# A change to a kernel

A Trainium2 kernel in Tile. Each change is traced through the code before it is run; then its result is given, and at the end why.

## The inputs

From the reference program:

~~~python
D_MODEL = 1024
BATCH = 1
SEQ = 512
DEPTH = 2
GRID_W = 64
CTX_LEN = 256
N_MIXERS = 4
QBLOCK = 128
ROPE_BASE = 10000.0
LN_EPS = 1e-5
RMS_EPS = 1e-6
NEG_INF = -1e30
DEEPNORM_ALPHA = (2.0 * DEPTH) ** 0.25
DEEPNORM_BETA = (8.0 * DEPTH) ** -0.25
MLA_HEADS = 16
MLA_NOPE_DIM = 64
MLA_ROPE_DIM = 32
MLA_V_DIM = 64
MLA_Q_LORA = 384
MLA_KV_LORA = 256
NA_HEADS = 16
NA_HEAD_DIM = 64
NA_ROWS = 8
NA_COLS = 16
NA_QCOLS = 16
NA_KCOLS = 32
DIFF_HEADS = 8
DIFF_HEAD_DIM = 64
SWA_HEADS = 16
SWA_KV_HEADS = 4
SWA_HEAD_DIM = 64
SWA_WINDOW = 128
FFN_HIDDEN = 2816
FFN_CONV = 3
kernel_name = 'hybrid_diffusion_prefix_trunk'
~~~

The reference program's inputs, by name, type and shape:

~~~text
x: float32 [1, 512, 1024]
c: float32 [1, 1024]
ctx: float32 [1, 256, 1024]
c_ctx: float32 [1024]
ada_w: float32 [2, 1024, 6144]
ada_b: float32 [2, 6144]
ln1_g: float32 [2, 1024]
ln1_b: float32 [2, 1024]
ln2_g: float32 [2, 1024]
ln2_b: float32 [2, 1024]
ffn_w_in: float32 [2, 1024, 5632]
ffn_conv_w: float32 [2, 3, 5632]
ffn_conv_b: float32 [2, 5632]
ffn_w_out: float32 [2, 2816, 1024]
mla_w_in: float32 [1, 1024, 672]
mla_q_norm: float32 [1, 384]
mla_kv_norm: float32 [1, 256]
mla_w_qb: float32 [1, 384, 1536]
mla_w_kvb: float32 [1, 256, 2048]
mla_w_o: float32 [1, 1024, 1024]
na_w_qkv: float32 [1, 1024, 3072]
na_rpb: float32 [1, 16, 15, 31]
na_w_o: float32 [1, 1024, 1024]
diff_w_qkv: float32 [0, 1024, 3072]
diff_lambda: float32 [0, 4, 64]
diff_subln: float32 [0, 128]
diff_w_o: float32 [0, 1024, 1024]
swa_w_qkv: float32 [0, 1024, 1536]
swa_sinks: float32 [0, 16]
swa_w_o: float32 [0, 1024, 1024]
~~~

## The kernel

This version passes the check below.

~~~python
from contextlib import ExitStack
import concourse.bass as bass
import concourse.tile as tile
from concourse import mybir
from concourse.masks import make_identity
from concourse._compat import with_exitstack
F32 = mybir.dt.float32
F32R = mybir.dt.float32r
AF = mybir.ActivationFunctionType
ALU = mybir.AluOpType
AX = mybir.AxisListType
PSUM = bass.MemoryType.PSUM
DRAM = bass.MemoryType.DRAM
D = 1024
S = 512
C = 256
T = S + C
NH = 16
KD = D // 128
FC = 22
ALPHA = 4.0 ** 0.25
LN_EPS = 1e-5
RMS_EPS = 1e-6
MLA_SCALE = 96.0 ** -0.5
NA_SCALE = 64.0 ** -0.5
GEOM = (0, 1, 1, 2)
BAND = (0, 64, 192, 256)
NVK = ((0, 1), (6, 7), (7, 8), (2, 3))
RPB = 15 * 31
PAD = 32
def f(ap):
    return ap.bitcast(F32)
def chunks(ap, k):
    return ap.rearrange("p (k n) -> p k n", k=k)
@with_exitstack
def trunk(ctx, tc, x, cx, cc, ada_w, ada_b, vec, ln1_g, ln1_b, ln2_g, ln2_b, w_in, w_out, m_in, m_qb,
          m_kvb, m_o, n_qkv, n_rpb, n_o, cs, kcs, msk, out, tap=None):
    nc = tc.nc
    tap = tap or (lambda *a: None)
    def pool(name, bufs=1, side=None, space=None):
        kw = {}
        if side:
            kw["side"] = side
        if space is not None:
            kw["space"] = space
        es = ExitStack()
        p = es.enter_context(tc.tile_pool(name=name, bufs=bufs, **kw))
        return p, es.close
    const, _c0 = pool("const")
    ctx.callback(_c0)
    dram, _c1 = pool("scr", space=DRAM)
    ctx.callback(_c1)
    small, _c2 = pool("small", bufs=4)
    ctx.callback(_c2)
    rawp, _c3 = pool("rawp")
    ctx.callback(_c3)
    vt = const.tile([128, vec.shape[1]], F32, name="vt")
    cct = const.tile([128, KD, 2], F32, name="cct")
    nc.sync.dma_start(cct, cc)
    nc.sync.dma_start(vt, vec)
    ident = const.tile([128, 128], F32, name="ident")
    make_identity(nc, ident)
    sil = const.tile([128, KD, 32], F32, name="sil")
    nc.vector.memset(sil, 0.0)
    nc.scalar.activation(sil[:, :, 0:2], cct, AF.Silu)
    mhalf = const.tile([128, 1], F32, name="mhalf")
    nc.vector.memset(mhalf, -0.5)
    fmp = const.tile([128, 2, 3, 2, 16], F32, name="fmp")
    comb = const.tile([128, 3, 2, 2, 8], F32, name="comb")
    QN, KN, LNV, CW, CB = 0, 3, 5, 5 + 64, 5 + 64 + 264
    def lnv(layer, which):
        return vt[:, LNV + (layer * 4 + which) * 8:LNV + (layer * 4 + which) * 8 + 8]
    gates = dram.tile([2, 2, 2, D], F32, name="gates")
    resid = dram.tile([3, T, D], F32, name="resid")
    rp = dram.tile([NH * RPB + 2 * PAD], F32, name="rp")
    zrow = const.tile([1, PAD], F32, name="zrow")
    nc.vector.memset(zrow, 0.0)
    def load(src, n=2048):
        raw = rawp.tile([128, 2048], F32, name="raw", tag="raw", bufs=2)
        last_load[0] = nc.sync.dma_start(raw[:, :n], src).ins
        return raw
    last_load = [None]
    def unit(src, n=2048, p=None, tag="w", bufs=3, eng="p", size=None):
        raw = load(src, n)
        p = p or stream
        hi = p.tile([128, size or 2048], F32R, name=tag + "h", tag=tag + "h", bufs=bufs)
        lo = p.tile([128, size or 2048], F32R, name=tag + "l", tag=tag + "l", bufs=bufs)
        for a in range(0, n, 1024):
            b = min(a + 1024, n)
            nc.scalar.copy(hi[:, a:b], raw[:, a:b])
        for i, a in enumerate(range(0, n, 512)):
            b = min(a + 512, n)
            e = nc.gpsimd if eng == "p" or (eng == "m" and i % 3 == 0) else nc.vector
            e.tensor_tensor(lo[:, a:b], raw[:, a:b], f(hi[:, a:b]), op=ALU.subtract)
        return hi, lo
    def mm3(ps, ah, al, bh, bl, start, stop):
        nc.tensor.matmul(ps, ah, bh, start=start, stop=False)
        nc.tensor.matmul(ps, ah, bl, start=False, stop=False)
        nc.tensor.matmul(ps, al, bh, start=False, stop=stop)
    ada_sb = {}
    def ada_begin(layer, g):
        sb = adap.tile([128, 512], F32, name="adasb", tag="adasb", bufs=1)
        src = bass.AP(tensor=ada_b.tensor, offset=ada_b.offset + (layer * 3 + g) * 2048,
                      ap=[[512, 4], [0, 32], [1, 512]])
        nc.sync.dma_start(sb, src)
        ada_sb[layer, g] = sb
    def ada_rows(layer, g, k0, k1, psp):
        sb = ada_sb[layer, g]
        ps = psp.tile([128, 512], F32, name="adaps", tag="pj", bufs=1)
        for k in range(k0, k1):
            raw = load(ada_w[layer, g, k])
            for j in range(4):
                nc.tensor.matmul(ps[32 * j:32 * j + 32, :], sil[:, k, :], raw[:, 512 * j:512 * j + 512],
                                 start=(k == k0), stop=(k == k1 - 1), tile_position=(0, 32 * j),
                                 skip_group_check=True)
        nc.vector.tensor_tensor(sb, ps, sb, op=ALU.add)
    def ada_end(layer, g, psp):
        sb = ada_sb[layer, g]
        tr = psp.tile([128, 4, 128], F32, name="adatr", tag="pj", bufs=1)
        for i in range(4):
            nc.tensor.transpose(tr[:, i, :], sb[:, 128 * i:128 * i + 128], ident)
        for s in range(2):
            nc.vector.tensor_copy(fmp[:, layer, g, s, :].rearrange("p (j i) -> p j i", j=4),
                                  tr.rearrange("p i (j r) -> p j i r", r=32)[:, :, :, s])
        for s in range(2):
            for j in range(2):
                p = 32 * (j if g == 1 else j + 2) + s
                if g:
                    nc.sync.dma_start(gates[layer, g - 1, s:s + 1, 512 * j:512 * j + 512], sb[p:p + 1, :])
    def ada_pieces():
        for layer, g in ((0, 1), (0, 2), (1, 0), (1, 1), (1, 2)):
            for k in range(0, KD, 2):
                def piece(layer=layer, g=g, k=k):
                    if k == 0:
                        ada_begin(layer, g)
                    ada_rows(layer, g, k, k + 2, ps1)
                    if k == KD - 2:
                        ada_end(layer, g, ps1)
                yield piece
    def combine(slot, layer, which, sc, sh):
        for s in range(2):
            a1 = small.tile([128, 8], F32, name="a1", tag="a1")
            nc.vector.tensor_scalar(a1, sc[:, s], 1.0, None, op0=ALU.add)
            nc.vector.tensor_tensor(comb[:, slot, s, 0], lnv(layer, which), a1, op=ALU.mult)
            nc.vector.tensor_tensor(a1, lnv(layer, which + 1), a1, op=ALU.mult)
            nc.vector.tensor_tensor(comb[:, slot, s, 1], a1, sh[:, s], op=ALU.add)
    def bcast(p, src, tag):
        t = p.tile([128, D], F32, name="bc_" + tag, tag=tag, bufs=1)
        nc.sync.dma_start(t, src.to_broadcast([128, D]))
        return t
    opool, close_o = pool("o0", side="left")
    o = opool.tile([128, 8, T], F32, name="o")
    cpool, close_c = pool("c0", side="right")
    cqh = cpool.tile([128, 3, T], F32R, name="cqh")
    cql = cpool.tile([128, 3, T], F32R, name="cql")
    ckh = cpool.tile([128, 2, T], F32R, name="ckh")
    ckl = cpool.tile([128, 2, T], F32R, name="ckl")
    kph = cpool.tile([128, T], F32R, name="kph")
    kpl = cpool.tile([128, T], F32R, name="kpl")
    adap, close_ada = pool("adap", side="right")
    p0, close_p0 = pool("p0", side="left")
    psA, close_psA = pool("psA", space=PSUM)
    ah = p0.tile([128, KD, T], F32R, name="ah")
    al = p0.tile([128, KD, T], F32R, name="al")
    ada_begin(0, 0)
    ada_rows(0, 0, 0, KD, psA)
    ada_end(0, 0, psA)
    kct = p0.tile([128, 4, 2, 16], F32, name="kct")
    nc.sync.dma_start(kct, kcs)
    xT = o
    win = []
    def load_x(t):
        xt = p0.tile([128, D], F32, name="xt", tag="xt", bufs=2)
        nc.sync.dma_start(xt, x[t * 128:t * 128 + 128] if t < 4 else cx[(t - 4) * 128:(t - 4) * 128 + 128])
        for hf in range(2):
            tr = psA.tile([128, 4, 128], F32, name="xtr", tag="tr", bufs=2)
            for i in range(4):
                k = hf * 4 + i
                nc.tensor.transpose(tr[:, i, :], xt[:, k * 128:k * 128 + 128], ident)
            nc.scalar.copy(xT[:, hf * 4:hf * 4 + 4, t * 128:t * 128 + 128], tr)
    load_x(0)
    for c0, c1 in ((0, 3), (3, 6), (6, 8)):
        n = (c1 - c0) * 672
        win.append(unit(m_in[:, c0 * 672:c1 * 672], n, p=p0, tag="wi", eng="m"))
    with tc.issue_after(last_load[0]):
        for t in range(1, 6):
            load_x(t)
    sc1 = p0.tile([128, 2, 8], F32, name="sc1")
    nc.vector.tensor_scalar(sc1, fmp[:, 0, 0, :, 8:16], 1.0, None, op0=ALU.add)
    sh1 = fmp[:, 0, 0, :, 0:8]
    for t in range(6):
        s = int(t >= 4)
        tl = slice(t * 128, t * 128 + 128)
        for k in range(KD):
            nc.vector.tensor_scalar(xT[:, k, tl], xT[:, k, tl], sc1[:, s, k:k + 1], sh1[:, s, k:k + 1],
                                    op0=ALU.mult, op1=ALU.add)
        nc.scalar.copy(ah[:, :, tl], xT[:, :, tl])
        nc.gpsimd.tensor_tensor(al[:, :, tl], xT[:, :, tl], f(ah[:, :, tl]), op=ALU.subtract)
        pq = psA.tile([128, 384], F32, name="pq", tag="pq", bufs=2)
        pk = psA.tile([128, 288], F32, name="pk", tag="pk", bufs=2)
        for k in range(KD):
            wh, wl = win[k // 3]
            base = (k % 3) * 672
            st, sp = k == 0, k == KD - 1
            mm3(pq, ah[:, k, tl], al[:, k, tl], wh[:, base:base + 384], wl[:, base:base + 384], st, sp)
            mm3(pk, ah[:, k, tl], al[:, k, tl], wh[:, base + 384:base + 672], wl[:, base + 384:base + 672],
                st, sp)
        junk = p0.tile([128, 384], F32, name="junk", tag="junk", bufs=2)
        ss = small.tile([128, 2], F32, name="ss", tag="ss")
        nc.scalar.activation(junk, pq, AF.Square, accum_out=ss[:, 0:1])
        nc.scalar.activation(junk[:, :256], pk[:, :256], AF.Square, accum_out=ss[:, 1:2])
        nc.gpsimd.tensor_scalar(ss[:, 0:1], ss[:, 0:1], 1.0 / 384, RMS_EPS, op0=ALU.mult, op1=ALU.add)
        nc.gpsimd.tensor_scalar(ss[:, 1:2], ss[:, 1:2], 1.0 / 256, RMS_EPS, op0=ALU.mult, op1=ALU.add)
        nc.gpsimd.tensor_tensor(ss, ss, mhalf.to_broadcast([128, 2]), op=ALU.pow)
        nt = p0.tile([128, 5, 128], F32, name="nt", tag="nt", bufs=2)
        nc.scalar.activation(nt[:, 0:3], pq, AF.Copy, scale=ss[:, 0:1])
        nc.scalar.activation(nt[:, 3:5], pk[:, :256], AF.Copy, scale=ss[:, 1:2])
        ke = p0.tile([128, 4, 32], F32, name="ke", tag="ke", bufs=2)
        if t < 4:
            x1, x2 = pk[:, 256:272], pk[:, 272:288]
            co, si = kct[:, t, 0], kct[:, t, 1]
            kw = p0.tile([128, 4, 16], F32, name="kw", tag="kw", bufs=2)
            nc.vector.tensor_tensor(kw[:, 0], x1, co, op=ALU.mult)
            nc.vector.tensor_tensor(kw[:, 1], x2, si, op=ALU.mult)
            nc.vector.tensor_tensor(kw[:, 2], x2, co, op=ALU.mult)
            nc.vector.tensor_tensor(kw[:, 3], x1, si, op=ALU.mult)
            for i in range(4):
                nc.gpsimd.tensor_tensor(ke[:, i, 0:16], kw[:, 0], kw[:, 1], op=ALU.subtract)
                nc.gpsimd.tensor_tensor(ke[:, i, 16:32], kw[:, 2], kw[:, 3], op=ALU.add)
        else:
            nc.gpsimd.memset(ke, 0.0)
            nc.vector.tensor_copy(ke[:, 0], pk[:, 256:288])
            nc.vector.tensor_copy(ke[:, 2], pk[:, 256:288])
        t1 = psA.tile([128, 4, 128], F32, name="t1", tag="tr", bufs=2)
        t2 = psA.tile([128, 4, 128], F32, name="t2", tag="tr", bufs=2)
        for i in range(5):
            nc.tensor.transpose((t1 if i < 3 else t2)[:, i % 3, :], nt[:, i], ident)
        nc.tensor.transpose(t2[:, 2, :], ke.rearrange("p a b -> p (a b)"), ident)
        for i in range(5):
            ps = (t1 if i < 3 else t2)[:, i % 3, :]
            g = vt[:, (QN + i if i < 3 else KN + i - 3):(QN + i if i < 3 else KN + i - 3) + 1]
            dh, dl = (cqh[:, i, tl], cql[:, i, tl]) if i < 3 else (ckh[:, i - 3, tl], ckl[:, i - 3, tl])
            nc.scalar.activation(dh, ps, AF.Copy, scale=g)
            nc.vector.scalar_tensor_tensor(dl, ps, g, f(dh), op0=ALU.mult, op1=ALU.subtract)
        nc.scalar.copy(kph[:, tl], t2[:, 2, :])
        nc.vector.tensor_tensor(kpl[:, tl], t2[:, 2, :], f(kph[:, tl]), op=ALU.subtract)
    tap("cqh", cqh)
    tap("ckh", ckh)
    close_p0()
    close_psA()
    p1, close_p1 = pool("p1", side="left")
    ps1, close_ps1 = pool("ps1", space=PSUM)
    cst = p1.tile([128, 2, S], F32, name="cst")
    nc.sync.dma_start(cst, cs)
    kt = [[[p1.tile([128, T], F32R, name=f"k{par}{b}{n}") for n in "hl"] for par in range(2)] for b in range(2)]
    for b in range(2):
        for par, rows in ((0, slice(64, 128)), (1, slice(0, 64))):
            nc.gpsimd.tensor_copy(kt[b][par][0][rows], f(kph[rows]))
            nc.vector.tensor_copy(kt[b][par][1][rows], f(kpl[rows]))
    vts, qs, es, pts, wkv, wqb, raws = {}, {}, {}, {}, {}, {}, {}
    def w_load(g, which):
        src = m_kvb if which == "k" else m_qb
        for part in range(2 if which == "k" else 3):
            raw = p1.tile([128, 512], F32, name="wr", tag="wr", bufs=3)
            nc.sync.dma_start(raw, src[g, :, part * 512:part * 512 + 512])
            raws[g, which, part] = raw
    def w_split(g, which, part, eng=None):
        n = 1024 if which == "k" else 1536
        if part == 0:
            d = wkv if which == "k" else wqb
            d[g] = [p1.tile([128, n], F32R, name="w" + which + i, tag="w" + which + i, bufs=1) for i in "hl"]
        hi, lo = (wkv if which == "k" else wqb)[g]
        sl = slice(part * 512, part * 512 + 512)
        raw = raws[g, which, part]
        nc.scalar.copy(hi[:, sl], raw)
        (eng or nc.gpsimd).tensor_tensor(lo[:, sl], raw, f(hi[:, sl]), op=ALU.subtract)
    def v_tile(g, t, tag="pj"):
        kvh, kvl = wkv[g]
        tl = slice(t * 128, t * 128 + 128)
        ps = ps1.tile([128, 4, 64], F32, name="vps", tag=tag, bufs=2 if tag == "tr" else 1)
        for c in range(2):
            b = c * 512 + 256
            mm3(ps, ckh[:, c, tl], ckl[:, c, tl], kvh[:, b:b + 256], kvl[:, b:b + 256], c == 0, c == 1)
        v = p1.tile([128, 4, 128], F32R, name="v", tag="v", bufs=9)
        nc.scalar.copy(v[:, :, 0:64], ps)
        nc.vector.tensor_tensor(v[:, :, 64:128], ps, f(v[:, :, 0:64]), op=ALU.subtract)
        vts[g, t] = v
    def k_part(hp, part, tag="pj"):
        a, n = ((0, 512), (512, 256))[part]
        kvh, kvl = wkv[hp // 2]
        ps = ps1.tile([128, 512], F32, name="kps", tag=tag, bufs=2 if tag == "tr" else 1)
        for c in range(2):
            b = c * 512 + (hp % 2) * 128
            mm3(ps[:, :n], kvh[:, b:b + 128], kvl[:, b:b + 128], ckh[:, c, a:a + n], ckl[:, c, a:a + n],
                c == 0, c == 1)
        sides = ((0, slice(0, 64)), (1, slice(64, 128)))
        for par, rows in sides:
            nc.scalar.copy(kt[hp % 2][par][0][rows, a:a + n], ps[rows, :n])
        for par, rows in sides:
            kh, kl = kt[hp % 2][par]
            nc.vector.tensor_tensor(kl[rows, a:a + n], ps[rows, :n], f(kh[rows, a:a + n]), op=ALU.subtract)
    def q_part(h, part, tag="pj"):
        a, n = ((0, 512), (512, 256))[part]
        qwh, qwl = wqb[h // 4]
        if part == 0:
            qs[h] = [p1.tile([128, m], F32R, name=nm, tag=nm, bufs=2)
                     for nm, m in (("rh", S), ("rl", S), ("qh", T), ("ql", T))]
        rh, rl, qh, ql = qs[h]
        ps = ps1.tile([128, 512], F32, name="qps", tag=tag, bufs=2 if tag == "tr" else 1)
        for c in range(3):
            b = (c * 4 + h % 4) * 128
            mm3(ps[:, :n], qwh[:, b:b + 128], qwl[:, b:b + 128], cqh[:, c, a:a + n], cql[:, c, a:a + n],
                c == 0, c == 2)
        nc.scalar.activation(qh[:, a:a + n], ps[:, :n], AF.Copy, scale=MLA_SCALE)
        if part == 0:
            rt = p1.tile([128, S], F32, name="rt", tag="rt", bufs=1)
            nc.vector.tensor_tensor(rt, ps, cst[:, h % 2], op=ALU.mult)
            nc.scalar.copy(rh, rt)
            nc.gpsimd.tensor_tensor(rl, rt, f(rh), op=ALU.subtract)
        nc.vector.scalar_tensor_tensor(ql[:, a:a + n], ps[:, :n], MLA_SCALE, f(qh[:, a:a + n]), op0=ALU.mult,
                                       op1=ALU.subtract)
    def score(h, qg, i):
        rh, rl, qh, ql = qs[h]
        kh, kl = kt[h // 2 % 2][h % 2]
        n = T if qg < 2 else C
        tl = slice(qg * 256 + i * 128, qg * 256 + i * 128 + 128)
        ps = ps1.tile([128, 1024], F32, name="sc", tag="sc", bufs=2)
        if qg < 2:
            mm3(ps[:, 0:512], rh[:, tl], rl[:, tl], kh[:, 0:512], kl[:, 0:512], True, True)
        mm3(ps[:, n - 256:n], qh[:, tl], ql[:, tl], kh[:, 512:768], kl[:, 512:768], True, True)
        st = small.tile([128, 4], F32, name="st", tag="st", bufs=8)
        nc.vector.tensor_reduce(st[:, 0:1], ps[:, :n], axis=AX.X, op=ALU.max, negate=True)
        es[h, qg, i] = [p1.tile([128, T], F32, name="e", tag="e", bufs=4), st, ps, n]
    def expo(h, qg, i):
        e, st, ps, n = es[h, qg, i]
        nc.scalar.activation(e[:, :n], ps[:, :n], AF.Exp, bias=st[:, 0:1], scale=1.0, accum_out=st[:, 1:2])
    def unit_sum(h, qg, i):
        e, st, ps, n = es[h, qg, i]
        nc.vector.reciprocal(st[:, 2:3], st[:, 1:2])
        nc.gpsimd.tensor_scalar(e[:, :n], e[:, :n], st[:, 2:3], 1.0, op0=ALU.mult, op1=ALU.mult)
    def tran(h, qg, u):
        tr = ps1.tile([128, 2, 256], F32, name="ptr", tag="tr", bufs=2)
        for kk in range(2):
            for i in range(2):
                b = (u * 2 + kk) * 128
                nc.tensor.transpose(tr[:, kk, i * 128:i * 128 + 128], es[h, qg, i][0][:, b:b + 128], ident)
        ph = p1.tile([128, 2, 256], F32R, name="ph", tag="ph", bufs=4)
        pl = p1.tile([128, 2, 256], F32R, name="pl", tag="pl", bufs=4)
        pts[h, qg, u] = ph, pl, tr
    def tran_hi(h, qg, u):
        ph, pl, tr = pts[h, qg, u]
        nc.scalar.copy(ph, tr)
    def tran_lo(h, qg, u):
        ph, pl, tr = pts[h, qg, u]
        nc.vector.tensor_tensor(pl, tr, f(ph), op=ALU.subtract)
    pvs = {}
    def pval(h, qg, u):
        kp = 3 if qg < 2 else 1
        if u == 0:
            pvs[h, qg] = ps1.tile([128, 256], F32, name="pv", tag="pv", bufs=1)
        pv = pvs[h, qg]
        ph, pl, _ = pts[h, qg, u]
        for j, pt in ((0, ph), (1, pl)):
            for kk in range(2):
                t = u * 2 + kk if qg < 2 else 4 + kk
                nc.tensor.matmul(pv, vts[h // 4, t][:, h % 4, :], pt[:, kk], start=(u == 0 and j == 0 and kk == 0),
                                 stop=(u == kp - 1 and j == 1 and kk == 1))
    def pout(h, qg):
        pv = pvs[h, qg]
        rows = slice(64 * (h % 2), 64 * (h % 2) + 64)
        other = slice(64 * (1 - h % 2), 64 * (1 - h % 2) + 64)
        ot = p1.tile([128, 256], F32, name="ot", tag="ot", bufs=2)
        nc.scalar.copy(ot[rows], pv[other])
        nc.vector.tensor_tensor(o[rows, h // 2, qg * 256:qg * 256 + 256], pv[rows], ot[rows], op=ALU.add)
    pieces = ada_pieces()
    ada = lambda: next(pieces)()
    def fills(h, qg):
        g, r, n = h // 4, h % 4, h + 1
        q0 = lambda: q_part(n, 0)
        q1 = lambda: q_part(n, 1)
        k0 = lambda: k_part(n // 2, 0)
        k1 = lambda: k_part(n // 2, 1)
        v = lambda t, gg=g: (lambda: v_tile(gg, t))
        wl = lambda w: (lambda: w_load(g + 1, w))
        ws = lambda w, p: (lambda: w_split(g + 1, w, p))
        F = {(0, 0): ([v(3), v(4)], [v(5), q0]), (0, 1): ([q1], [ada]), (0, 2): ([], [ada]),
             (1, 0): ([q0], [q1]), (1, 1): ([k0], [k1]), (1, 2): ([wl("k"), ada], [ws("k", 0)]),
             (2, 0): ([q0, ws("k", 1)], [q1, wl("q")]), (2, 1): ([v(0, g + 1), ws("q", 0)], [ada, ws("q", 1)]),
             (2, 2): ([v(1, g + 1)], [ws("q", 2)]),
             (3, 0): ([q0], [q1]), (3, 1): ([k0], [k1]), (3, 2): ([v(2, g + 1)], [ada])}[r, qg]
        if g == 3:
            last = {(1, 2): ([ada], []), (2, 0): ([q0], [q1]), (2, 1): ([], [ada]), (2, 2): ([], []),
                    (3, 0): ([], []), (3, 1): ([], []), (3, 2): ([], [ada])}
            F = last.get((r, qg), F)
        return F
    w_load(0, "k")
    w_load(0, "q")
    man = tc.manual_schedule()
    man.__enter__()
    w_split(0, "k", 0, nc.vector)
    w_split(0, "k", 1, nc.vector)
    for part in range(3):
        w_split(0, "q", part, nc.vector)
    k_part(0, 0, "tr")
    k_part(0, 1, "pj")
    q_part(0, 0, "tr")
    q_part(0, 1, "tr")
    v_tile(0, 0, "pj")
    v_tile(0, 1, "tr")
    v_tile(0, 2, "pv")
    order = [(h, qg) for h in range(NH) for qg in range(3)]
    for n, cur in enumerate(order + [None]):
        prev = order[n - 1] if n else None
        un = 0 if prev is None else (3 if prev[1] < 2 else 1)
        f1, f2 = fills(*cur) if cur else ([], [])
        if cur:
            score(*cur, 0)
            expo(*cur, 0)
        if prev:
            tran(*prev, 0)
            tran_hi(*prev, 0)
        if cur:
            score(*cur, 1)
        if un > 1:
            tran(*prev, 1)
            tran_hi(*prev, 1)
        if cur:
            expo(*cur, 1)
        if prev:
            tran_lo(*prev, 0)
        if un > 1:
            tran_lo(*prev, 1)
        if cur:
            unit_sum(*cur, 0)
            unit_sum(*cur, 1)
        for x_ in f1:
            x_()
        if prev:
            pval(*prev, 0)
        if un > 1:
            tran(*prev, 2)
            tran_hi(*prev, 2)
            tran_lo(*prev, 2)
            pval(*prev, 1)
        for x_ in f2:
            x_()
        if un > 1:
            pval(*prev, 2)
        if prev:
            pout(*prev)
    man.__exit__(None, None, None)
    tap("o", o)
    close_p1()
    close_ps1()
    close_ada()
    close_c()
    stream, close_stream = pool("stream", side="right")
    ctx.callback(close_stream)
    for slot, layer, which, pc, ph_ in ((0, 0, 0, 2, 1), (1, 0, 2, 0, 0), (2, 1, 0, 2, 1)):
        src = layer + (slot == 1)
        sc = fmp[:, src, pc, :, 8 * (slot == 1):8 * (slot == 1) + 8]
        sh = fmp[:, src, ph_, :, (0 if slot == 1 else 8):(8 if slot == 1 else 16)]
        combine(slot, layer, which, sc, sh)
    def norm(z):
        st = small.tile([128, 2, 6], F32, name="bn", tag="bn")
        for i in range(2):
            nc.vector.bn_stats(st[:, i], z[:, 512 * i:512 * i + 512])
        mv = small.tile([128, 2], F32, name="mv", tag="mv")
        nc.vector.bn_aggr(mv, st)
        rs = small.tile([128, 1], F32, name="rs", tag="rs")
        nc.gpsimd.tensor_scalar(rs, mv[:, 1:2], LN_EPS, 1.0, op0=ALU.add, op1=ALU.mult)
        nc.gpsimd.tensor_tensor(rs, rs, mhalf, op=ALU.pow)
        nc.vector.tensor_scalar(z, z, mv[:, 0:1], rs, op0=ALU.subtract, op1=ALU.mult)
    def to_features(z, t, s, slot, dh, dl, wp, psp, trtag):
        ft = wp.tile([128, D], F32, name="ft", tag="ut1" if slot == 1 else "ft", bufs=2)
        ft = chunks(ft, KD)
        for hf in range(2):
            tr = psp.tile([128, 4, 128], F32, name="ltr", tag=trtag, bufs=2)
            for i in range(4):
                k = hf * 4 + i
                nc.tensor.transpose(tr[:, i, :], z[:, k * 128:k * 128 + 128], ident)
            for i in range(4):
                k = hf * 4 + i
                nc.scalar.activation(ft[:, k], tr[:, i, :], AF.Identity, bias=comb[:, slot, s, 1, k:k + 1],
                                     scale=comb[:, slot, s, 0, k:k + 1])
        if slot == 1 and t < 4:
            src = ft.rearrange("p k (h n) -> p k h n", h=8)
            dh, dl = (w[:, :, 0:S].rearrange("p k (h t n) -> p t k h n", h=8, t=4)[:, t] for w in (dh, dl))
        else:
            tl = slice(t * 128, t * 128 + 128)
            src, dh, dl = ft, dh[:, :, tl], dl[:, :, tl]
        nc.scalar.copy(dh, src)
        nc.gpsimd.tensor_tensor(dl, src, f(dh), op=ALU.subtract)
    apool, close_a = pool("ap", side="right")
    ctx.callback(close_a)
    def new_a():
        return (apool.tile([128, KD, T], F32R, name="a2h", tag="a2h", bufs=1),
                apool.tile([128, KD, T], F32R, name="a2l", tag="a2l", bufs=1))
    def mixer_out(layer, slot, o, w_o, nt, tiles):
        wp, close_wp = pool(f"wo{layer}", side="left")
        psp, close_ps = pool(f"pswo{layer}", space=PSUM)
        xw = wp.tile([128, 2048], F32R, name="xwh"), wp.tile([128, 2048], F32R, name="xwl")
        us = [unit(w_o[u], eng="m") for u in range(3)]
        raw = load(w_o[3])
        nc.scalar.copy(xw[0], raw)
        nc.vector.tensor_tensor(xw[1], raw, f(xw[0]), op=ALU.subtract)
        us.append(xw)
        g1 = [bcast(wp, gates[layer, 0, s:s + 1], f"g1{s}") for s in range(2 if nt > 4 else 1)]
        dh, dl = new_a()
        for t in range(nt):
            s = int(t >= 4)
            tl = slice(t * 128, t * 128 + 128)
            xt = wp.tile([128, D], F32, name="xr", tag="xr", bufs=2)
            nc.sync.dma_start(xt, tiles(t))
            oh = wp.tile([128, 8, 128], F32R, name="oh", tag="oh", bufs=1)
            ol = wp.tile([128, 8, 128], F32R, name="ol", tag="ol", bufs=1)
            nc.scalar.copy(oh, o[:, :, tl])
            nc.vector.tensor_tensor(ol, o[:, :, tl], f(oh), op=ALU.subtract)
            z = wp.tile([128, D], F32, name="z", tag="z", bufs=2)
            for hf in range(2):
                hs = slice(hf * 512, hf * 512 + 512)
                ps = psp.tile([128, 512], F32, name="yps", tag="y", bufs=4)
                for c in range(8):
                    wh, wl = us[c // 2]
                    b = (c % 2) * 1024 + hf * 512
                    mm3(ps, oh[:, c], ol[:, c], wh[:, b:b + 512], wl[:, b:b + 512], c == 0, c == 7)
                nc.vector.tensor_tensor(z[:, hs], ps, g1[s][:, hs], op=ALU.mult)
                if layer == 0:
                    nc.vector.scalar_tensor_tensor(z[:, hs], xt[:, hs], ALPHA, z[:, hs], op0=ALU.mult,
                                                   op1=ALU.add)
                else:
                    nc.vector.tensor_tensor(z[:, hs], xt[:, hs], z[:, hs], op=ALU.add)
            norm(z)
            to_features(z, t, s, slot, dh, dl, wp, psp, "tr")
            nc.sync.dma_start(resid[layer * 2, tl], z)
        close_wp()
        close_ps()
        return dh, dl
    def ffn(layer, ah, al, nt, out_slot, groups):
        n_tok = nt * 128
        wp, close_wp = pool(f"ff{layer}", side="left")
        psp, close_ps = pool(f"psff{layer}", space=PSUM)
        g2 = [bcast(wp, gates[layer, 1, s:s + 1], f"g2{s}") for s in range(2 if nt > 4 else 1)]
        def affine(g, b, scaled):
            eg, eb = bcast(wp, g, "eg"), bcast(wp, b, "eb")
            if scaled:
                nc.gpsimd.tensor_scalar(eg, eg, ALPHA, 1.0, op0=ALU.mult, op1=ALU.mult)
                nc.gpsimd.tensor_scalar(eb, eb, ALPHA, 1.0, op0=ALU.mult, op1=ALU.mult)
            return eg, eb
        acc = wp.tile([128, nt, D], F32, name="acc")
        hs_, e2 = {}, []
        def up(c):
            wh, wl = unit(w_in[layer, c], eng="m" if c < 3 else "p")
            cw = vt[:, CW + (layer * FC + c) * 6:CW + (layer * FC + c) * 6 + 6]
            cb = vt[:, CB + (layer * FC + c) * 2:CB + (layer * FC + c) * 2 + 2]
            pl = [psp.tile([128, 512], F32, name=f"u{i}", tag=f"u{i}", bufs=2) for i in range(2)]
            segs = [(0, 512, [pl[0], pl[1]])]
            if nt > 4:
                pc = psp.tile([128, 512], F32, name="uc", tag="uc", bufs=2)
                segs.append((512, 256, [pc[:, 0:256], pc[:, 256:512]]))
            ut = [wp.tile([128, D], F32, name=f"ut{i}", tag=f"ut{i}", bufs=2)[:, :n_tok] for i in range(2)]
            for a, n, ps in segs:
                for i in (1, 0):
                    for k in range(KD):
                        b = k * 256 + i * 128
                        mm3(ps[i], wh[:, b:b + 128], wl[:, b:b + 128], ah[:, k, a:a + n], al[:, k, a:a + n],
                            k == 0, k == KD - 1)
                for i in (1, 0):
                    u, p = ut[i][:, a:a + n], ps[i]
                    nc.scalar.activation(u, p, AF.Identity, bias=cb[:, i:i + 1],
                                         scale=cw[:, 3 * i + 1:3 * i + 2])
                    nc.vector.scalar_tensor_tensor(u[:, 1:], p[:, :n - 1], cw[:, 3 * i:3 * i + 1], u[:, 1:],
                                                   op0=ALU.mult, op1=ALU.add)
                    nc.vector.scalar_tensor_tensor(u[:, :n - 1], p[:, 1:], cw[:, 3 * i + 2:3 * i + 3],
                                                   u[:, :n - 1], op0=ALU.mult, op1=ALU.add)
            nc.scalar.activation(ut[1], ut[1], AF.Silu)
            if layer == 0:
                hm = wp.tile([128, n_tok], F32, name="hm", tag="hm", bufs=1)
                nat = [z[:, 0:S].rearrange("p (t r h c) -> p r t h c", t=4, r=2, h=8) for z in ut]
                prm = hm[:, 0:S].rearrange("p (t h r c) -> p r t h c", t=4, r=2, h=8)
                for r in range(2):
                    nc.vector.tensor_tensor(prm[:, r], nat[0][:, r], nat[1][:, r], op=ALU.mult)
                nc.vector.tensor_tensor(hm[:, S:], ut[0][:, S:], ut[1][:, S:], op=ALU.mult)
            else:
                hm = ut[0]
                nc.vector.tensor_tensor(hm, ut[0], ut[1], op=ALU.mult)
            hh = wp.tile([128, n_tok], F32R, name="hh", tag="hh", bufs=4)
            hl = wp.tile([128, n_tok], F32R, name="hl", tag="hl", bufs=4)
            nc.scalar.copy(hh, hm)
            nc.vector.tensor_tensor(hl, hm, f(hh), op=ALU.subtract)
            hs_[c] = hh, hl
        wo = {}
        def fold(t, eg, eb):
            s = int(t >= 4)
            a = acc[:, t]
            rt = wp.tile([128, D], F32, name="rr", tag="rr", bufs=1)
            if layer == 0 and t < 4:
                for r in range(2):
                    for hb in range(8):
                        nc.sync.dma_start(rt[hb * 16 + r * 8:hb * 16 + r * 8 + 8],
                                          resid[0, t * 128 + r * 64 + hb * 8:t * 128 + r * 64 + hb * 8 + 8])
            else:
                nc.sync.dma_start(rt, resid[layer * 2, t * 128:t * 128 + 128])
            nc.gpsimd.tensor_tensor(a, a, g2[s], op=ALU.mult)
            nc.vector.tensor_tensor(rt, rt, eg, op=ALU.mult)
            nc.gpsimd.tensor_tensor(a, a, eb, op=ALU.add)
            nc.gpsimd.tensor_tensor(a, a, rt, op=ALU.add)
        def down(gi):
            c0, c1 = groups[gi]
            last = gi == len(groups) - 1
            ws = {}
            for c in range(c0, c1, 2):
                ws[c] = unit(w_out[layer, c // 2])
            if last:
                a2 = new_a() if out_slot is not None else None
            for t in range(nt):
                s = int(t >= 4)
                tl = slice(t * 128, t * 128 + 128)
                a = acc[:, t]
                for hf in range(2):
                    sl = slice(hf * 512, hf * 512 + 512)
                    ps = psp.tile([128, 512], F32, name="ops", tag="u1" if last and hf else "tr", bufs=2)
                    for c in range(c0, c1):
                        hh, hl = hs_[c]
                        wh, wl = ws[c - (c - c0) % 2]
                        b = ((c - c0) % 2) * 1024 + hf * 512
                        mm3(ps, hh[:, tl], hl[:, tl], wh[:, b:b + 512], wl[:, b:b + 512], c == c0, c == c1 - 1)
                    if gi == 0:
                        nc.scalar.copy(a[:, sl], ps)
                    elif not last:
                        nc.vector.tensor_tensor(a[:, sl], ps, a[:, sl], op=ALU.add)
                    else:
                        nc.vector.tensor_tensor(ps, ps, g2[s][:, sl], op=ALU.mult)
                        nc.vector.tensor_tensor(a[:, sl], ps, a[:, sl], op=ALU.add)
                if last:
                    norm(a)
                    if out_slot is not None:
                        to_features(a, t, s, out_slot, a2[0], a2[1], wp, psp, "u0")
                    if out_slot is None or t < 4:
                        nc.vector.tensor_tensor(a, a, e2[0][0], op=ALU.mult)
                        nc.gpsimd.tensor_tensor(a, a, e2[0][1], op=ALU.add)
                        if out_slot is None:
                            nc.sync.dma_start(out[tl], a)
                        else:
                            for r in range(2):
                                for hb in range(8):
                                    nc.sync.dma_start(
                                        resid[1, t * 128 + r * 64 + hb * 8:t * 128 + r * 64 + hb * 8 + 8],
                                        a[hb * 16 + r * 8:hb * 16 + r * 8 + 8])
            if gi == len(groups) - 2:
                e1 = affine(ln1_g[layer:layer + 1], ln1_b[layer:layer + 1], True)
                for t in range(nt):
                    fold(t, *e1)
                e2.append(affine(ln2_g[layer:layer + 1], ln2_b[layer:layer + 1], out_slot is not None))
            return a2 if last else None
        done = 0
        res = None
        for c in range(FC):
            up(c)
            while done < len(groups) and (groups[done][1] <= c or c == FC - 1):
                res = down(done)
                done += 1
        close_wp()
        close_ps()
        return res
    GR0 = [(i, i + 2) for i in range(0, 18, 2)] + [(18, 22)]
    a2 = mixer_out(0, 0, o, m_o, 6,
                   lambda t: x[t * 128:t * 128 + 128] if t < 4 else cx[(t - 4) * 128:(t - 4) * 128 + 128])
    tap("a2h", a2[0])
    close_o()
    a3 = ffn(0, a2[0], a2[1], 6, 1, GR0)
    tap("a3h", a3[0])
    ah, al = a3
    o1pool, close_o1 = pool("o1", side="left")
    o = o1pool.tile([128, 8, S], F32, name="on")
    p4, close_p4 = pool("p4", side="left")
    ps4, close_ps4 = pool("ps4", space=PSUM)
    nc.sync.dma_start(rp[0:PAD], zrow[0, :])
    nc.sync.dma_start(rp[PAD + NH * RPB:], zrow[0, :])
    nc.sync.dma_start(rp[PAD:PAD + NH * RPB], n_rpb)
    mt = p4.tile([128, 3, 2, 32], F32, name="mt")
    nc.sync.dma_start(mt, msk)
    vb = {}
    def na_v(g, wh, wl):
        for t, a in ((0, 0), (1, 128), (2, 256), (3, 384), (4, S), (5, S + 128)):
            ps = ps4.tile([128, 4, 64], F32, name="vps", tag="pj", bufs=2)
            for k in range(KD):
                mm3(ps, ah[:, k, a:a + 128], al[:, k, a:a + 128], wh[:, k * 256:k * 256 + 256],
                    wl[:, k * 256:k * 256 + 256], k == 0, k == KD - 1)
            v = p4.tile([128, 4, 128], F32R, name="vn", tag="vn", bufs=13)
            nc.scalar.copy(v[:, :, 0:64], ps)
            nc.vector.tensor_tensor(v[:, :, 64:128], ps, f(v[:, :, 0:64]), op=ALU.subtract)
            vb[g, t] = v
        for i in range(3):
            v = p4.tile([128, 4, 128], F32R, name="vn", tag="vn", bufs=13)
            nc.vector.tensor_copy(v[0:64], f(vb[g, i][64:128]))
            nc.scalar.copy(v[64:128], f(vb[g, i + 1][0:64]))
            vb[g, 6 + i] = v
    def na_qk(hp, wh, wl):
        res = []
        q1 = [p4.tile([128, 4, 128], F32R, name=f"q1{i}", tag=f"q1{i}", bufs=1) for i in range(2)]
        q2 = [p4.tile([128, 4, 128], F32R, name=f"q2{i}", tag=f"q2{i}", bufs=1) for i in range(2)]
        kk = [p4.tile([128, T], F32R, name=f"kk{i}", tag=f"kk{i}", bufs=2) for i in range(2)]
        ps = ps4.tile([128, 512], F32, name="qp", tag="pj", bufs=2)
        for k in range(KD):
            mm3(ps, wh[:, k * 256:k * 256 + 128], wl[:, k * 256:k * 256 + 128], ah[:, k, 0:S], al[:, k, 0:S],
                k == 0, k == KD - 1)
        pv = ps.rearrange("p (j n) -> p j n", j=4)
        for i in range(2):
            me, ot = slice(64 * i, 64 * i + 64), slice(64 - 64 * i, 128 - 64 * i)
            qs = p4.tile([128, 4, 128], F32, name="qs", tag="qs", bufs=1)
            nc.vector.tensor_scalar(qs[me], pv[me], NA_SCALE, None, op0=ALU.mult)
            nc.scalar.copy(q1[i][me], qs[me])
            nc.vector.tensor_tensor(q2[i][me], qs[me], f(q1[i][me]), op=ALU.subtract)
            nc.scalar.copy(q1[i][ot], f(q1[i][me]))
            nc.vector.tensor_copy(q2[i][ot], f(q2[i][me]))
        for a, n in ((0, 512), (512, 256)):
            ps = ps4.tile([128, 512], F32, name="kp", tag="pj", bufs=2)
            for k in range(KD):
                b = k * 256 + 128
                mm3(ps[:, :n], wh[:, b:b + 128], wl[:, b:b + 128], ah[:, k, a:a + n], al[:, k, a:a + n],
                    k == 0, k == KD - 1)
            for i in range(2):
                me, ot = slice(64 * i, 64 * i + 64), slice(64 - 64 * i, 128 - 64 * i)
                nc.scalar.copy(kk[i][me, a:a + n], ps[me, :n])
                nc.vector.tensor_tensor(kk[i][ot, a:a + n], ps[me, :n], f(kk[i][me, a:a + n]), op=ALU.subtract)
        return q1, q2, kk
    def na_head(h, qk):
        q1, q2, kk = (z[h % 2] for z in qk)
        br = p4.tile([128, 272], F32, name="br", tag="br", bufs=2)
        for hb in range(2):
            src = bass.AP(tensor=rp.tensor, offset=rp.offset + PAD + (h + 1) * RPB - 7 * 31 - 265 + 1 + 8 * hb,
                          ap=[[31, 8], [1, 8], [1, 265]])
            nc.sync.dma_start(br[64 * hb:64 * hb + 64, 0:265], src)
        bm = p4.tile([128, 3, 256], F32, name="bm", tag="bm", bufs=2)
        for gm in range(3):
            w = br[:, 248 + 8 * gm:]
            src = bass.AP(tensor=w.tensor, offset=w.offset, ap=[w.ap[0], [-8, 4], [-31, 8], [-1, 8]])
            dst = bm[:, gm].rearrange("p (a m c) -> p a m c", a=4, m=8)
            mv = [mt[:, gm, i].rearrange("p (a c) -> p a c", a=4).unsqueeze(2).to_broadcast([128, 4, 8, 8])
                  for i in range(2)]
            nc.gpsimd.tensor_tensor(dst, src, mv[0], op=ALU.mult)
            nc.gpsimd.tensor_tensor(dst, dst, mv[1], op=ALU.add)
        rows = slice(64 * (h % 2), 64 * (h % 2) + 64)
        other = slice(64 - 64 * (h % 2), 128 - 64 * (h % 2))
        for jj in range(2):
            pv = ps4.tile([128, 2, 256], F32, name="pvn", tag="pv", bufs=2)
            for j in (2 * jj, 2 * jj + 1):
                ps = ps4.tile([128, 512], F32, name="scn", tag="sc", bufs=2)
                bd = kk[:, BAND[j]:BAND[j] + 256]
                nc.tensor.matmul(ps[:, 0:256], q1[:, j], bd, start=True, stop=False)
                nc.tensor.matmul(ps[:, 0:256], q2[:, j], bd, start=False, stop=True)
                nc.tensor.matmul(ps[:, 256:512], q1[:, j], kk[:, 512:768], start=True, stop=False)
                nc.tensor.matmul(ps[:, 256:512], q2[:, j], kk[:, 512:768], start=False, stop=True)
                nc.vector.tensor_tensor(ps[:, 0:256], ps[:, 0:256], bm[:, GEOM[j]], op=ALU.add)
                st = small.tile([128, 4], F32, name="st", tag="st", bufs=8)
                nc.vector.tensor_reduce(st[:, 0:1], ps, axis=AX.X, op=ALU.max)
                nc.vector.tensor_scalar(st[:, 1:2], st[:, 0:1], -1.0, None, op0=ALU.mult)
                e = p4.tile([128, 512], F32, name="en", tag="en", bufs=3)
                nc.scalar.activation(e, ps, AF.Exp, bias=st[:, 1:2], scale=1.0, accum_out=st[:, 2:3])
                nc.vector.reciprocal(st[:, 3:4], st[:, 2:3])
                nc.gpsimd.tensor_scalar(e, e, st[:, 3:4], 1.0, op0=ALU.mult, op1=ALU.mult)
                tr = ps4.tile([128, 4, 128], F32, name="trn", tag="tr", bufs=2)
                for i in range(4):
                    nc.tensor.transpose(tr[:, i, :], e[:, i * 128:i * 128 + 128], ident)
                pt = p4.tile([128, 4, 2, 128], F32R, name="pt", tag="pt", bufs=2)
                nc.scalar.copy(pt[:, :, 0], tr)
                nc.vector.tensor_tensor(pt[:, :, 1], tr, f(pt[:, :, 0]), op=ALU.subtract)
                keys = [NVK[j][0], NVK[j][1], 4, 5]
                for i in range(4):
                    nc.tensor.matmul(pv[:, j % 2, :], vb[h // 4, keys[i]][:, h % 4, :], pt[:, i],
                                     start=(i == 0), stop=(i == 3))
            ot = p4.tile([128, 2, 256], F32, name="otn", tag="otn", bufs=1)
            nc.scalar.copy(ot[rows], pv[other])
            nc.vector.tensor_tensor(ot[rows], pv[rows], ot[rows], op=ALU.add)
            dst = o[rows, h // 2, :].rearrange("p (r b c) -> p b r c", r=8, b=8)
            for j in range(2):
                jb = 2 * (2 * jj + j)
                nc.gpsimd.tensor_tensor(dst[:, jb:jb + 2],
                                        ot[rows, j, 0:128].rearrange("p (b r c) -> p b r c", b=2, r=8),
                                        ot[rows, j, 128:256].rearrange("p (b r c) -> p b r c", b=2, r=8),
                                        op=ALU.add)
    for g in range(4):
        wh, wl = unit(n_qkv[3 * g])
        na_v(g, wh, wl)
        for hp in (2 * g, 2 * g + 1):
            wh, wl = unit(n_qkv[3 * g + 1 + hp % 2])
            qk = na_qk(hp, wh, wl)
            for h in (2 * hp, 2 * hp + 1):
                na_head(h, qk)
    tap("on", o)
    close_p4()
    close_ps4()
    a4 = mixer_out(1, 2, o, n_o, 4, lambda t: resid[1, t * 128:t * 128 + 128])
    close_o1()
    ffn(1, a4[0], a4[1], 4, None, GR0)
def layout(i):
    import numpy as np
    g = lambda n: np.asarray(i[n])
    con = np.ascontiguousarray
    col = lambda v: v.reshape(-1, 128).T
    r = {}
    r["x"] = con(g("x").reshape(S, D))
    r["cx"] = con(g("ctx").reshape(C, D))
    r["cc"] = con(np.stack([g("c").reshape(KD, 128).T, g("c_ctx").reshape(KD, 128).T], -1))
    r["ada_w"] = con(g("ada_w").reshape(2, KD, 128, 3, 2048).transpose(0, 3, 1, 2, 4))
    r["ada_b"] = con(g("ada_b"))
    v = [col(g("mla_q_norm")[0]), col(g("mla_kv_norm")[0])]
    for l in range(2):
        v += [col(g(n)[l]) for n in ("ln1_g", "ln1_b", "ln2_g", "ln2_b")]
    for l in range(2):
        v.append(g("ffn_conv_w")[l].reshape(3, 2, FC, 128).transpose(3, 2, 1, 0).reshape(128, -1))
    for l in range(2):
        v.append(g("ffn_conv_b")[l].reshape(2, FC, 128).transpose(2, 1, 0).reshape(128, -1))
    r["vec"] = con(np.concatenate(v, 1))
    for n in ("ln1_g", "ln1_b", "ln2_g", "ln2_b"):
        r[n] = con(g(n))
    r["w_in"] = con(g("ffn_w_in").reshape(2, KD, 128, 2, FC, 128).transpose(0, 4, 2, 1, 3, 5)).reshape(2, FC, 128, 2048)
    r["w_out"] = con(g("ffn_w_out").reshape(2, 11, 2, 128, D).transpose(0, 1, 3, 2, 4)).reshape(2, 11, 128, 2048)
    r["m_in"] = con(g("mla_w_in")[0].reshape(KD, 128, 672).transpose(1, 0, 2)).reshape(128, -1)
    qb = g("mla_w_qb")[0].reshape(3, 128, NH, 96)
    sw = list(range(80, 96)) + list(range(64, 80))
    ev = list(range(96)) + sw
    od = list(range(64, 96)) + sw + list(range(64))
    qb = np.stack([qb[:, :, h][:, :, ev if h % 2 == 0 else od] for h in range(NH)], 2)
    r["m_qb"] = con(qb.reshape(3, 128, 4, 4, 128).transpose(2, 1, 0, 3, 4)).reshape(4, 128, 1536)
    kv = g("mla_w_kvb")[0].reshape(2, 128, 4, 4, 2, 64)
    r["m_kvb"] = con(kv.transpose(2, 1, 0, 4, 3, 5)).reshape(4, 128, 1024)
    r["m_o"] = con(g("mla_w_o")[0].reshape(4, 2, 128, D).transpose(0, 2, 1, 3)).reshape(4, 128, 2048)
    w = g("na_w_qkv")[0].reshape(KD, 128, 3, D)
    us = []
    for u in range(4):
        us.append(w[:, :, 2, 256 * u:256 * u + 256])
        for p in (2 * u, 2 * u + 1):
            us.append(np.concatenate([w[:, :, 0, 128 * p:128 * p + 128], w[:, :, 1, 128 * p:128 * p + 128]], -1))
    r["n_qkv"] = con(np.stack(us).transpose(0, 2, 1, 3)).reshape(12, 128, 2048)
    r["n_rpb"] = con(g("na_rpb").reshape(NH, RPB)[:, ::-1]).reshape(-1)
    r["n_o"] = con(g("na_w_o")[0].reshape(4, 2, 128, D).transpose(0, 2, 1, 3)).reshape(4, 128, 2048)
    t = np.arange(S)
    inv = np.float32(10000.0) ** (-np.arange(8, dtype=np.float32) / 8)
    ang = np.concatenate([(t // 64).astype(np.float32)[:, None] * inv, (t % 64).astype(np.float32)[:, None] * inv], -1)
    co, si = np.cos(ang).astype(np.float32), np.sin(ang).astype(np.float32)
    one = np.ones((64, S), np.float32)
    pe = np.concatenate([co.T, co.T, -si.T, si.T], 0)
    r["cs"] = con(np.stack([np.concatenate([one, pe]), np.concatenate([pe, one])], 1) * np.float32(MLA_SCALE))
    r["kcs"] = con(np.stack([co, si], 1).reshape(4, 128, 2, 16).transpose(1, 0, 2, 3))
    m = np.zeros((128, 3, 2, 32), np.float32)
    for gi, j in enumerate((0, 1, 3)):
        st = min(max(16 * j - 8, 0), 32)
        for p in range(128):
            qc = 16 * j + 8 * (p // 64) + p % 8
            ws = min(max(qc - 8, 0), 48)
            kc = st + np.arange(32)
            ok = (kc >= ws) & (kc < ws + 16)
            m[p, gi, 0] = ok
            m[p, gi, 1] = np.where(ok, 0.0, -1e30)
    r["msk"] = m
    return r
ORDER = ["x", "cx", "cc", "ada_w", "ada_b", "vec", "ln1_g", "ln1_b", "ln2_g", "ln2_b", "w_in", "w_out", "m_in",
         "m_qb", "m_kvb", "m_o", "n_qkv", "n_rpb", "n_o", "cs", "kcs", "msk"]
def kernel(**inputs):
    import numpy as np
    import concourse.bacc as bacc
    from concourse.bass_utils import run_bass_kernel_spmd
    arrays = layout(inputs)
    nc = bacc.Bacc("TRN2", target_bir_lowering=False, num_devices=1)
    args = [nc.dram_tensor(n, arrays[n].shape, mybir.dt.from_np(arrays[n].dtype), kind="ExternalInput").ap()
            for n in ORDER]
    out = nc.dram_tensor("out", (S, D), F32, kind="ExternalOutput").ap()
    with tile.TileContext(nc, schedule_with_timeline_sim=True) as tc:
        trunk(tc, *args, out)
    r = run_bass_kernel_spmd(nc, [{n: arrays[n] for n in ORDER}], core_ids=[0])
    return np.asarray(r.results[0]["out"]).reshape(1, S, D)
~~~

## The check

Each version is built for the chip and then run in the instruction-level simulator with its race detector on. The run must end, and the outputs must be finite and agree with the reference within bounds. A version can fail by a data race, a semaphore race, a deadlock, NaN or inf, wrong values, a read of memory that it has not written, or a refusal by the build. The simulator fills memory that was never written with NaN and refuses most reads of bytes that still belong to an earlier tile. Tile gives a tile its slot at its first write; tiles of one tag take their slots in the order in which the code first writes them, while other ready work may be reordered; a deadlock over slots is found when the kernel is built.

## Change 1, to the kernel above

~~~diff
--- before.py
+++ after.py
@@ -134,9 +134,8 @@
                     if k == 0:
                         ada_begin(layer, g)
                     ada_rows(layer, g, k, k + 2, ps1)
-                    if k == KD - 2:
-                        ada_end(layer, g, ps1)
                 yield piece
+            yield lambda layer=layer, g=g: ada_end(layer, g, ps1)
     def combine(slot, layer, which, sc, sh):
         for s in range(2):
             a1 = small.tile([128, 8], F32, name="a1", tag="a1")
@@ -373,26 +372,26 @@
         nc.scalar.copy(ot[rows], pv[other])
         nc.vector.tensor_tensor(o[rows, h // 2, qg * 256:qg * 256 + 256], pv[rows], ot[rows], op=ALU.add)
     pieces = ada_pieces()
-    ada = lambda: next(pieces)()
+    def ada():
+        x_ = next(pieces, None)
+        if x_:
+            x_()
     def fills(h, qg):
         g, r, n = h // 4, h % 4, h + 1
-        q0 = lambda: q_part(n, 0)
-        q1 = lambda: q_part(n, 1)
-        k0 = lambda: k_part(n // 2, 0)
-        k1 = lambda: k_part(n // 2, 1)
-        v = lambda t, gg=g: (lambda: v_tile(gg, t))
-        wl = lambda w: (lambda: w_load(g + 1, w))
-        ws = lambda w, p: (lambda: w_split(g + 1, w, p))
-        F = {(0, 0): ([v(3), v(4)], [v(5), q0]), (0, 1): ([q1], [ada]), (0, 2): ([], [ada]),
-             (1, 0): ([q0], [q1]), (1, 1): ([k0], [k1]), (1, 2): ([wl("k"), ada], [ws("k", 0)]),
-             (2, 0): ([q0, ws("k", 1)], [q1, wl("q")]), (2, 1): ([v(0, g + 1), ws("q", 0)], [ada, ws("q", 1)]),
-             (2, 2): ([v(1, g + 1)], [ws("q", 2)]),
-             (3, 0): ([q0], [q1]), (3, 1): ([k0], [k1]), (3, 2): ([v(2, g + 1)], [ada])}[r, qg]
-        if g == 3:
-            last = {(1, 2): ([ada], []), (2, 0): ([q0], [q1]), (2, 1): ([], [ada]), (2, 2): ([], []),
-                    (3, 0): ([], []), (3, 1): ([], []), (3, 2): ([], [ada])}
-            F = last.get((r, qg), F)
-        return F
+        end = g == 3
+        q0 = lambda: n < NH and q_part(n, 0)
+        q1 = lambda: n < NH and q_part(n, 1)
+        k0 = lambda: n < NH and k_part(n // 2, 0)
+        k1 = lambda: n < NH and k_part(n // 2, 1)
+        v = lambda t, gg=g + 1: (lambda: gg < 4 and v_tile(gg, t))
+        wl = lambda w: (lambda: end or w_load(g + 1, w))
+        ws = lambda w, p: (lambda: end or w_split(g + 1, w, p))
+        return {(0, 0): ([v(4, g)], [v(5, g)], [q0]), (0, 1): ([q1], [], [ada]), (0, 2): ([ada], [], [ada]),
+                (1, 0): ([q0], [q1], []), (1, 1): ([k0], [k1], [wl("k")]),
+                (1, 2): ([ada], [ws("k", 0)], [ws("k", 1)]),
+                (2, 0): ([q0], [q1], [wl("q")]), (2, 1): ([ada], [v(0)], [ws("q", 0)]),
+                (2, 2): ([v(1), ws("q", 1)], [ada], [ws("q", 2)]),
+                (3, 0): ([q0], [q1], []), (3, 1): ([k0], [k1], []), (3, 2): ([ada], [v(2)], [v(3)])}[r, qg]
     w_load(0, "k")
     w_load(0, "q")
     man = tc.manual_schedule()
@@ -408,17 +407,26 @@
     v_tile(0, 0, "pj")
     v_tile(0, 1, "tr")
     v_tile(0, 2, "pv")
+    v_tile(0, 3, "tr")
+    carry = []
+    def run(items):
+        for x_ in items:
+            x_()
     order = [(h, qg) for h in range(NH) for qg in range(3)]
     for n, cur in enumerate(order + [None]):
         prev = order[n - 1] if n else None
         un = 0 if prev is None else (3 if prev[1] < 2 else 1)
-        f1, f2 = fills(*cur) if cur else ([], [])
+        f1, f2, f3 = fills(*cur) if cur else ([], [], [])
         if cur:
             score(*cur, 0)
             expo(*cur, 0)
+        run(carry)
+        carry = []
+        run(f1)
         if prev:
             tran(*prev, 0)
             tran_hi(*prev, 0)
+            tran_lo(*prev, 0)
         if cur:
             score(*cur, 1)
         if un > 1:
@@ -426,15 +434,12 @@
             tran_hi(*prev, 1)
         if cur:
             expo(*cur, 1)
-        if prev:
-            tran_lo(*prev, 0)
+            unit_sum(*cur, 0)
         if un > 1:
             tran_lo(*prev, 1)
+        run(f2)
         if cur:
-            unit_sum(*cur, 0)
             unit_sum(*cur, 1)
-        for x_ in f1:
-            x_()
         if prev:
             pval(*prev, 0)
         if un > 1:
@@ -442,12 +447,12 @@
             tran_hi(*prev, 2)
             tran_lo(*prev, 2)
             pval(*prev, 1)
-        for x_ in f2:
-            x_()
+        run(f3)
         if un > 1:
-            pval(*prev, 2)
-        if prev:
+            carry = [lambda p_=prev: pval(*p_, 2), lambda p_=prev: pout(*p_)]
+        elif prev:
             pout(*prev)
+    run(carry)
     man.__exit__(None, None, None)
     tap("o", o)
     close_p1()
~~~

### Trace

1. The diff in order.
 - `ada_pieces`: `ada_end` leaves the k == 6 piece and becomes its own piece. It touches `adasb` (one slot), tag `pj` (one bank), `fmp` and `gates`.
 - `ada`: an exhausted generator becomes a no-op.
 - `fills`: returns three lists, places `v_tile`, `k_part`, `q_part`, `w_load`, `w_split` anew, and guards the ends with `n < NH`, `gg < 4`, `end`. Tags: `v` (9), `wkh/wkl` (1), `wqh/wql` (1), `wr` (3), `rh/rl/qh/ql` (2), `pj` (1).
 - Prologue: adds `v_tile(0, 3, "tr")`, `carry`, `run`.
 - Loop: `tran_lo(prev, 0)` and `unit_sum(cur, 0)` move earlier; `run(f1)` and `run(f2)` move; `pval(prev, 2)` and `pout(prev)` go into the next trip through `carry`. Tags: `tr` (2), `ph/pl` (4), `pv` (1).

2. Ada pieces. Is every piece still run, in order? There are five (layer, g) pairs with four row pieces and one end each: 25. Calls per head group are (0,1) one, (0,2) two, (1,2) one, (2,1) one, (2,2) one, (3,2) one: 7, so 28 over four groups. All 25 run and three calls do nothing. The lambda binds `layer=layer, g=g` and sits after the k loop.

 The next `ada_begin` rewrites the single `adasb` slot, but only in the piece after `ada_end`. The transposes and gate DMAs reading the old tile are therefore emitted first, and the slot's release refers to earlier instructions. Between the last `ada_rows` and `ada_end`, other `pj` tiles may pass; `ada_rows` has already drained its own with `nc.vector.tensor_tensor(sb, ps, sb, op=ALU.add)`, so no partial sum remains there.

3. The carried `pval`. Can `pv`, with one slot, be claimed while still held? On trip 1, cur=(0,1), prev=(0,0), `pval(prev,0)` creates pv and u=1 follows; u=2 and `pout` are carried. Trip 2 emits `score` and `expo` of (0,2), then the carry, and only later `pval((0,1),0)`. So the old `pv` is read by `pout` before the new first write.

 For prev=(h,2), un is 1 and `elif prev: pout(*prev)` runs at once, with stop true at u=0 because kp=1. The trip with cur=(15,2) carries (15,1); the None trip runs it, then handles (15,2). Nothing is dropped. The lambdas bind `p_=prev`.

4. Does the open group in `pv` survive the next `score`? A starting matmul clears bits over its whole bank on the quadrants it writes, as the Trainium skill's PSUM page states. The PSUM count is `sc` 2×2 banks, `tr` 2, `pj` 1, `pv` 1: eight. The score, `pj` and `tr` writes go to other banks, so the bits of `pv` are kept until u=2 adds.

5. `ph`/`pl`, four slots. Trip n writes tiles a, a+1, a+2; a+2 is read by the carry at the head of n+1. Trip n+1 writes a+3 (needs a−1, whose readers came earlier), a+4 (needs a, read by `pval(.,0)` in trip n), a+5 (needs a+1, read by u=1 in trip n). After a one-tile trip every earlier tile has been read. No claim points forward.

 `tr`: tile 2 of a trip needs tile 0, whose `tran_hi` and `tran_lo` are already emitted. The following trip's first needs the previous trip's second, also drained. `e`, four slots: the pair of trip n+1 takes the pair of n−1, whose transposes, including u=2, all sit in trip n; the carry reads `pts`, not `e`.

6. `v`, nine slots, is the tightest. Creation order is (g,0)…(g,5), then (g+1,0)…. For g=0 the prologue makes 0..3 and trip (0,0) makes 4 and 5. Group 1: index 6 at h=2 qg=1, index 7 at h=2 qg=2, index 8 at h=3 qg=2 f2, index 9 in f3 of that trip. Index 9 needs index 0, which is v(0,0).

 Is v(0,0) finished there? Its last reader is `pval((3,1),0)`, and in that trip prev=(3,1); `pval(*prev, 0)` and `pval(*prev, 1)` both precede `run(f3)`. It is. Index 10, in f1 of trip (4,0), needs v(0,1), read by the same call. Index 11, in f2, needs v(0,2), read by `pval((3,1),1)` one trip earlier.

 Index 12, at h=6, needs v(0,3), long finished; 13 and 14 need v(0,4) and v(0,5), whose last reader is `pval((3,2),0)` in trip (4,0). Group 2's index 15 needs index 6, the same pattern. The carried `pval((3,1),2)` reads v(0,4) and v(0,5), still in place.

 First reads: `pval((4,0),·)` begins in trip (4,1), after v(1,4) and v(1,5) were written in (4,0). For g=3, `gg < 4` skips.

7. Weights. `w_load` k sits at (1,1) f3, after `k_part` in f1 and f2; the splits at (1,2) replace `wkv[g]`, whose last readers are `k_part(2g+1)` at (1,1) and v(g,5) at (0,0). `v(0)` of g+1 at (2,1) finds both k parts split. `w_load` q at (2,0) needs three `wr` slots; the two k raws were consumed at (1,2).

 The q splits run at (2,1) f3, (2,2) f1 and f3, after q_part(4g+3) used the old `wqb` at (2,0). q_part(4g+4) follows at (3,0). k_part(2g+2) at (3,1) reads `wkv[g+1]` and writes `kt[0]`, whose heads 4g and 4g+1 are finished.

8. `q_part`. At h=0, q0 is in (0,0) f3 and q1 in (0,1) f1; `score(1,·)` is two trips later. With two slots the new tile takes head h−1's, last read by `score(h-1,2,1)` one trip before. For h=15 the guards on n=16 skip q and k, and `end` skips loads and splits.

9. `unit_sum(cur,0)` follows `expo(cur,0)`; its `st` and `e` are written. `tran_lo(prev,0)` follows `tran_hi`, which writes `ph`. The prologue's `v_tile(0, 3, "tr")` passes bufs=2 like its neighbours, and its bank is drained before the first `tran`. No new operand form or engine appears, and no SBUF tile or slot is added.

10. Weighing. Under the manual order every wait found points to an earlier instruction, and every read follows its write. The riskiest new access is v(g+1,3) taking v(g,0)'s slot within the trip of its last reader; it is closed by `pval(*prev, 0)` standing before `run(f3)`. The forecast is a pass.

Verdict before the run: it passes the check (chance of passing: 89 in 100).

### Result

The version passed the check.

## Why change 1 passed

A near version read memory that it had not written, or went out of bounds:

~~~text
RuntimeError: Attempt to read data for sbuf tensor fmp_80 (id: 11) accessed memory that's uninitialized
~~~

From that version to this one:

~~~diff
--- before.py
+++ after.py
@@ -387,5 +387,5 @@
         wl = lambda w: (lambda: end or w_load(g + 1, w))
         ws = lambda w, p: (lambda: end or w_split(g + 1, w, p))
-        return {(0, 0): ([v(4, g)], [v(5, g)], [q0]), (0, 1): ([q1], [], [ada]), (0, 2): ([], [ada], []),
+        return {(0, 0): ([v(4, g)], [v(5, g)], [q0]), (0, 1): ([q1], [], [ada]), (0, 2): ([ada], [], [ada]),
                 (1, 0): ([q0], [q1], []), (1, 1): ([k0], [k1], [wl("k")]),
                 (1, 2): ([ada], [ws("k", 0)], [ws("k", 1)]),
~~~

The easiest break is the ada schedule. The change makes `ada_end` a piece of its own, so five (layer, g) pairs give 5 × (4 + 1) = 25 pieces, `next(pieces, None)` skips silently once the pieces run out, and nothing is raised if the calls run out while pieces remain. The `fills` table must therefore hold at least 25 `ada` entries over four groups.

In this version `(0, 2): ([ada], [], [ada])` makes seven per group, 28 in all: every piece runs and three calls do nothing. In the near version that entry is `([], [ada], [])`: six per group, 24 in all. By count, the piece left over is the last, `ada_end(1, 2)`, the only writer of `fmp[:, 1, 2]`. `combine` for slot 2 takes `src` = 1 and `pc` = 2, so it reads `fmp[:, 1, 2, :, 0:8]`. The message names `fmp_80` as uninitialized and not the slice; by the count that slice is the only one left unwritten.

The deciding rule comes from the code (25 pieces against the calls) and from the check, which refuses `combine`'s read of memory never written. The other tight place, `v(g+1,3)` taking the slot of `v(g,0)`, holds because `pval(*prev, 0)` stands before `run(f3)`.

The trace in hindsight. The forecast was right. Step 2 decided it: 7 calls per group, 28 against 25 pieces, recounted and correct; the near version has 6 and 24. The step did not follow the count to `combine`, the reader that fails when the last `ada_end` is missing.

Step 9 is loose: `v_tile(0, 3, "tr")` "passes bufs=2 like its neighbours", but the call just before it, `v_tile(0, 2, "pv")`, passes 1; nothing rests on this. Step 5's rule for `tr`, that a trip's first tile needs the previous trip's second, holds only after a three-tile trip: after a one-tile trip it needs the third tile of the trip before that, which is also drained. Recounts of the eight PSUM banks, four `ph` slots, nine `v` slots and the carried `pval` agree with the code. The pass settles the doubts over `pv`, `v` and `wr` slots for the build and the simulator; a chip run is not run.

To carry over. When work is cut into more generator pieces and an exhausted or unfinished generator raises nothing, count the pieces against every scheduled call over all groups, then find who reads what the last piece writes.
